# A change to a kernel

A Trainium2 kernel in Tile. Each change is traced through the code before it is run; then its result is given, and at the end why.

## The inputs

From the reference program:

~~~python
D_MODEL = 2048
BATCH = 1
SEQ = 256
DEPTH = 2
RET_HEADS = 8
RET_QK_DIM = D_MODEL // 16
RET_V_DIM = 2 * RET_QK_DIM
RET_QK_WIDTH = RET_HEADS * RET_QK_DIM
RET_V_WIDTH = RET_HEADS * RET_V_DIM
RET_CHUNK = 128
RET_ROT_BASE = 10000.0
SWA_HEAD_DIM = 64
SWA_Q_HEADS = D_MODEL // SWA_HEAD_DIM
SWA_KV_HEADS = 8
SWA_Q_WIDTH = SWA_Q_HEADS * SWA_HEAD_DIM
SWA_KV_WIDTH = SWA_KV_HEADS * SWA_HEAD_DIM
SWA_WINDOW = 128
SWA_BLOCK = 128
IN_SPLITS = (RET_QK_WIDTH, RET_QK_WIDTH, RET_V_WIDTH, RET_V_WIDTH,
             SWA_Q_WIDTH, SWA_KV_WIDTH, SWA_KV_WIDTH, SWA_Q_WIDTH,
             D_MODEL, D_MODEL)
IN_WIDTH = sum(IN_SPLITS)
EPS = 1e-6
kernel_name = "hybrid_retention_swa_sink_adaln"
_drawn_inputs = setup_inputs
def setup_inputs(seed: int = 0) -> dict:
    key = jax.random.key(seed)
    ks = jax.random.split(key, 14)
    d = D_MODEL
    f32 = jnp.float32
    nrm = lambda k, shape: jax.random.normal(k, shape, f32)
    return {
        "x": nrm(ks[0], (BATCH, SEQ, d)),
        "c": nrm(ks[1], (BATCH, d)),
        "norm_w": 1.0 + 0.02 * nrm(ks[2], (DEPTH, d)),
        "ada_w": nrm(ks[3], (DEPTH, d, 3 * d)) * (0.5 * d ** -0.5),
        "ada_b": 0.01 * nrm(ks[4], (DEPTH, 3 * d)),
        "w_in": nrm(ks[5], (DEPTH, d, IN_WIDTH)) * (d ** -0.5),
        "ret_gn_w": 1.0 + 0.02 * nrm(ks[6], (DEPTH, RET_V_WIDTH)),
        "attn_sinks": nrm(ks[7], (DEPTH, SWA_Q_HEADS)),
        "w_ret_o": nrm(ks[8], (DEPTH, RET_V_WIDTH, d)) * (RET_V_WIDTH ** -0.5),
        "w_swa_o": nrm(ks[9], (DEPTH, SWA_Q_WIDTH, d)) * (SWA_Q_WIDTH ** -0.5),
        "w_out": nrm(ks[10], (DEPTH, d, d)) * (d ** -0.5),
        "final_norm_w": 1.0 + 0.02 * nrm(ks[11], (d,)),
    }
def setup_inputs(seed=0):
    import zlib
    import numpy as np
    out = dict(_drawn_inputs(seed))
    spreads = {}
    factors = {'norm_w': 8.0, 'ada_b': 7.167, 'ret_gn_w': 8.0, 'attn_sinks': 8.0, 'final_norm_w': 2.909}
    for name, (base, spread) in spreads.items():
        noise = np.random.default_rng([zlib.crc32(name.encode()), seed]).standard_normal(out[name].shape)
        drawn = base * np.exp(spread * noise) if base else spread * noise
        out[name] = __import__('jax').numpy.asarray(drawn.astype(out[name].dtype))
    for name, factor in factors.items():
        out[name] = (out[name] * factor).astype(out[name].dtype)
    return out
~~~

## The kernel

This version passes the check below.

~~~python
from collections import deque
from contextlib import ExitStack
import numpy as np
import concourse.bass as bass
import concourse.tile as tile
from concourse import mybir
from concourse._compat import with_exitstack
F32 = mybir.dt.float32
F32R = mybir.dt.float32r
AF = mybir.ActivationFunctionType
ALU = mybir.AluOpType
PSUM = bass.MemoryType.PSUM
DRAM = bass.MemoryType.DRAM
P = 128
D = 2048
S = 256
L = 2
KT = D // P
NC = 512
TK = 2
EPS = 1e-6
RH, RD, RV = 8, 128, 256
QH, KVH, HD = 32, 8, 64
NEG = -1e30
SLICES = ((3, 4, 4, 5), (8, 8))
LOOKAHEAD = 3
STEP_BUDGET = 1.4
PE_ONLY = 0.05
RET_CHUNKS = [(kind, g) for g in range(4) for kind in ("qk", "rg", "rv")]
REST = ([("mr", c) for c in range(4)] + [("ro", c) for c in range(4)] + [("sk", 0), ("sv", 0)]
        + [(kind, g) for g in range(4) for kind in ("sq", "sg")] + [("ms", c) for c in range(4)]
        + [("so", c) for c in range(4)] + [("wo", c) for c in range(4)])
SEQ = RET_CHUNKS + REST
IN_SEQ = [c for c in SEQ if c[0] not in ("ro", "so", "wo")]
FEATURE_MAJOR = ("qk", "sq", "sk", "sg")
def column_order():
    off = np.cumsum([0, 1024, 1024, 2048, 2048, 2048, 512, 512, 2048, 2048])
    starts = dict(zip(("rq", "rk", "rv", "rg", "sq", "sk", "sv", "sg", "mr", "ms"), (int(o) for o in off)))
    def halves(base, g):
        first = [np.arange(base + RD * h, base + RD * h + 64) for h in (2 * g, 2 * g + 1)]
        return first + [a + 64 for a in first]
    return [np.concatenate(halves(starts["rq"], c) + halves(starts["rk"], c)) if kind == "qk"
            else starts[kind] + NC * c + np.arange(NC) for kind, c in IN_SEQ]
def slice_bounds(l):
    edges = np.cumsum((0,) + SLICES[l])
    return [(int(a), int(b)) for a, b in zip(edges[:-1], edges[1:])]
def ada_blocks():
    blocks = []
    for l in range(L):
        for s, (k0, k1) in enumerate(slice_bounds(l)):
            feats = np.arange(k0 * P, k1 * P)
            blocks.append((("mod", l, s), l, np.concatenate([feats, D + feats])))
        blocks.append((("gate", l), l, 2 * D + np.arange(D)))
    return blocks
@with_exitstack
def trunk(ctx: ExitStack, tc: tile.TileContext, x, cT, normT, adabT, win, wro, wso, wout, gnT, sinks, fnw,
          cosT, sinT, decayT, swamask, identc, adaw, out):
    nc = tc.nc
    DVE, ACT, PE, POOL, SP = nc.vector, nc.scalar, nc.tensor, nc.gpsimd, nc.sync
    def pool(name, bufs=1, **kw):
        return ctx.enter_context(tc.tile_pool(name=name, bufs=bufs, **kw))
    const, upool, rapool, sigpool = pool("const"), pool("upool"), pool("rapool"), pool("sigpool", 4)
    wpool, small = pool("wpool", 4), pool("small", 2)
    dpool = pool("dpool", space=DRAM)
    pmm, pat = pool("pmm", 2, space=PSUM), pool("pat", space=PSUM)
    def load_const(shape, src, name):
        t = const.tile(shape, F32, name=name)
        ACT.dma_start(out=t, in_=src)
        return t
    free_banks, bank_of = deque(range(4)), {}
    def bank():
        while not free_banks:
            for gen in list(active):
                if turn(gen) is None:
                    active.remove(gen)
        b = free_banks.popleft()
        t = pat.tile([P, 512], F32, name=f"ps{b}")
        bank_of[id(t)] = (b, t)
        return t
    def release(*tiles):
        for t in tiles:
            free_banks.append(bank_of.pop(id(t))[0])
    def banks(n):
        yield from until(lambda: len(free_banks) >= n)
        return [bank() for _ in range(n)]
    def mm(o, lhsT, rhs, start, stop):
        PE.matmul(o, lhsT=lhsT, rhs=rhs, start=start, stop=stop, skip_group_check=True)
    def mm3(o, lh, ll, rh, rl, first, last):
        mm(o, lh, rh, first, False)
        mm(o, lh, rl, False, False)
        mm(o, ll, rh, False, last)
    def tt(o, a, b, op):
        DVE.tensor_tensor(out=o, in0=a, in1=b, op=op)
    def split(hi, lo, src):
        ACT.activation(hi, src, AF.Copy)
        tt(lo, src, hi.bitcast(F32), ALU.subtract)
    def tokens(ps):
        return ps.rearrange("p (t n) -> p t n", t=2)
    def feats(ps):
        return ps.rearrange("p (f s) -> p f s", f=4)
    def act_tiles(source, name):
        return [tuple(source.tile([P, 4, S], F32R, name=f"{name}{part}{c}", bufs=1) for part in "hl") for c in range(4)]
    urgent, waiting, active = deque(), deque(), []
    state = {"width": 2, "credit": 0.0, "ada": None, "ada_left": 0}
    def turn(gen):
        try:
            return next(gen)
        except StopIteration:
            return None
    def run_background(budget):
        state["credit"] = min(state["credit"], 0.0) + budget
        pace[1] += pace[0]
        while pace[1] >= 1.0 and pace[2] not in done:
            pace[1] -= 1.0
            state["credit"] -= ada_turn()
        for _ in range(2):
            if urgent:
                cost = turn(urgent[0])
                if cost is None:
                    urgent.popleft()
                else:
                    state["credit"] -= cost
        while waiting and len(active) < state["width"]:
            active.append(waiting.popleft())
        for gen in list(active):
            if state["credit"] <= 0:
                break
            cost = turn(gen)
            while cost == PE_ONLY:
                cost = turn(gen)
            active.remove(gen)
            if cost is not None:
                active.append(gen)
                state["credit"] -= cost
    def flush():
        while urgent:
            cost = turn(urgent[0])
            if cost is None:
                urgent.popleft()
            elif cost == 0.0:
                for gen in list(active):
                    if turn(gen) is None:
                        active.remove(gen)
                while waiting and len(active) < state["width"]:
                    active.append(waiting.popleft())
    def drain():
        flush()
        while active or waiting:
            while waiting and len(active) < state["width"]:
                active.append(waiting.popleft())
            for gen in list(active):
                if turn(gen) is None:
                    active.remove(gen)
    def until(cond):
        while not cond():
            yield 0.0
    def broadcast_columns(row, cols):
        ps = bank()
        for f in range(4):
            b = small.tile([P, P], F32, name="bcast")
            DVE.tensor_scalar(out=b, in0=ones, scalar1=cols[:, f:f + 1], scalar2=None, op0=ALU.mult)
            mm(ps[:, f * P:(f + 1) * P], b, ident, f == 0, True)
        ACT.activation(row, ps, AF.Copy)
        release(ps)
    c_pad = sigpool.tile([P, D // 2], F32, name="sig"), sigpool.tile([P, D // 2], F32, name="sig")
    for i, t in enumerate(c_pad):
        POOL.memset(t, 0.0)
        SP.dma_start(out=t[0:1, :], in_=cT[i:i + 1, :])
    ident = load_const([P, P], identc, "ident")
    norm_t = load_const([P, L, KT], normT, "norm_t")
    adab_t = load_const([P, L, 48], adabT, "adab_t")
    ones = const.tile([P, P], F32, name="ones")
    DVE.memset(ones, 1.0)
    mhalf = const.tile([P, 2], F32, name="mhalf")
    DVE.memset(mhalf, -0.5)
    c_row = const.tile([P, D], F32, name="c_row")
    for i in range(4):
        ps = bank()
        mm(ps, ones, c_pad[i // 2][:, (i % 2) * NC:(i % 2 + 1) * NC], True, True)
        ACT.activation(c_row[:, i * NC:(i + 1) * NC], ps, AF.Silu)
        release(ps)
    shift = const.tile([P, L, KT], F32, name="shift")
    scale = const.tile([P, L, KT], F32, name="scale")
    gate = const.tile([P, L, KT], F32, name="gate")
    def ada_block(key, l, src):
        nf = src.shape[0]
        part = small.tile([P, 32, 2], F32, name="ada_part")
        for f in range(nf):
            for h in range(2):
                raw = state.get("ada_pool", wpool).tile([P, TK * NC], F32, name="w_raw")
                SP.dma_start(out=raw, in_=src[f, :, h * 1024:(h + 1) * 1024])
                DVE.tensor_tensor_reduce(out=raw, in0=raw, in1=c_row[:, h * 1024:(h + 1) * 1024], scale=1.0, scalar=0.0,
                                         op0=ALU.mult, op1=ALU.add, accum_out=part[:, f, h:h + 1])
                yield 1.25
        tot = small.tile([P, 32], F32, name="ada_tot")
        tt(tot[:, 0:nf], part[:, 0:nf, 0], part[:, 0:nf, 1], ALU.add)
        if key[0] == "gate":
            tt(gate[:, l, :], tot[:, 0:nf], adab_t[:, l, 32:48], ALU.add)
        else:
            k0, k1 = slice_bounds(l)[key[2]]
            n = k1 - k0
            tt(shift[:, l, k0:k1], tot[:, 0:n], adab_t[:, l, k0:k1], ALU.add)
            tt(scale[:, l, k0:k1], tot[:, n:nf], adab_t[:, l, 16 + k0:16 + k1], ALU.add)
            DVE.scalar_tensor_tensor(out=scale[:, l, k0:k1], in0=scale[:, l, k0:k1], scalar=1.0,
                                     in1=norm_t[:, l, k0:k1], op0=ALU.add, op1=ALU.mult)
        yield 0.3
        done.add(key)
    done = set()
    ada_queue = deque()
    pace = [0.0, 0.0, None]
    def ada_turn():
        while ada_queue:
            cost = turn(ada_queue[0])
            if cost is not None:
                return cost
            ada_queue.popleft()
        return 0.0
    def ada_pace(key, steps_left):
        units = 2 * blocks[key].shape[0] + 1
        pace[:] = [units / steps_left, 0.0, key]
    def ada_finish(key):
        while key not in done and ada_turn():
            pass
    weights = {"ro": wro, "so": wso, "wo": wout}
    def source(l, kind, c):
        return weights[kind][l, c] if kind in weights else win[l, IN_SEQ.index((kind, c))]
    def slice_order(l, s):
        return RET_CHUNKS[::-1] if (len(SLICES[l]) - s) % 2 == 0 else RET_CHUNKS
    tasks = []
    for l in range(L):
        tasks += [(l, chunk, k0, k1) for s, (k0, k1) in enumerate(slice_bounds(l)) for chunk in slice_order(l, s)]
        tasks += [(l, chunk, 0, KT) for chunk in REST]
    steps = [(n, k, min(TK, k1 - k)) for n, (l, chunk, k0, k1) in enumerate(tasks) for k in range(k0, k1, TK)]
    progress = {"prep": 0, "step": 0, "task": 0}
    ready = {}
    def prep(upto):
        while progress["prep"] < min(upto, len(steps)):
            i = progress["prep"]
            n, k, nk = steps[i]
            raw = wpool.tile([P, TK * NC], F32, name="w_raw")[:, 0:nk * NC]
            SP.dma_start(out=raw.rearrange("p (k c) -> p k c", k=nk), in_=source(tasks[n][0], *tasks[n][1])[:, k:k + nk, :])
            if tasks[n][1] == ("wo", 3) and k < KT // 2:
                hi = rapool.tile([P, TK * NC], F32R, name=f"ral{k // TK}", bufs=1)
                lo = sigpool.tile([P, TK * NC], F32R, name="sig")
            else:
                hi = wpool.tile([P, TK * NC], F32R, name="w_hi")[:, 0:nk * NC]
                lo = wpool.tile([P, TK * NC], F32R, name="w_lo")[:, 0:nk * NC]
            split(hi, lo, raw)
            ready[i] = (hi, lo)
            progress["prep"] += 1
    def gemm(act, ps=None):
        n = progress["task"]
        l, (kind, c), k0, k1 = tasks[n]
        progress["task"] += 1
        fresh = ps is None
        if fresh:
            ps = pmm.tile([P, 1024], F32, name="ps_mm")
        while progress["step"] < len(steps) and steps[progress["step"]][0] == n:
            i = progress["step"]
            progress["step"] += 1
            ahead = LOOKAHEAD
            if (kind, c) == ("wo", 2):
                ahead += steps[i][1] // (2 * TK)
            prep(i + 1 + ahead)
            hi, lo = ready.pop(i)
            _, k, nk = steps[i]
            for j in range(nk):
                kk = k + j
                ah, al = (a[:, kk % 4, :] for a in act[kk // 4])
                first, last = fresh and kk == k0, kk == k1 - 1
                ks = slice(j * NC, (j + 1) * NC)
                passes = ((ah, hi), (al, hi), (ah, lo))
                if kind in FEATURE_MAJOR:
                    for f in range(4):
                        for m, (a, w) in enumerate(passes):
                            mm(ps[:, f * S:(f + 1) * S], w[:, j * NC + f * P:j * NC + (f + 1) * P], a,
                               first and m == 0 and f % 2 == 0, last and m == 2)
                else:
                    for t in range(2):
                        for m, (a, w) in enumerate(passes):
                            mm(ps[:, t * 512:(t + 1) * 512], a[:, t * P:(t + 1) * P], w[:, ks],
                               first and m == 0, last and m == 2)
            run_background(STEP_BUDGET * nk / TK)
        flush()
        return ps
    def gemm_halves(act, finish):
        n, base = progress["task"], progress["step"]
        progress["task"] += 1
        ps = pmm.tile([P, 1024], F32, name="ps_mm")
        count = KT // TK
        for t in range(2):
            for x in range(count):
                i = base + (x if t == 0 else (x + count // 2) % count)
                prep(min(i + 2 + LOOKAHEAD, base + count) if t == 0 else base + count + (x + 1 if x < count // 2 else 0))
                hi, lo = ready[i]
                for j in range(TK):
                    kk = steps[i][1] + j
                    ah, al = (a[:, kk % 4, t * P:(t + 1) * P] for a in act[kk // 4])
                    for m, (a, w) in enumerate(((ah, hi), (al, hi), (ah, lo))):
                        mm(ps[:, t * NC:(t + 1) * NC], a, w[:, j * NC:(j + 1) * NC],
                           x == 0 and j == 0 and m == 0, x == count - 1 and j == TK - 1 and m == 2)
                if t == 0:
                    run_background(STEP_BUDGET / 2)
            finish(t, ps)
        for i in range(base, base + count):
            ready.pop(i)
        progress["step"] = base + count
    def square_sums(h, sums, n, t):
        junk = bank()
        ACT.activation(junk, h[:, t, :], AF.Square, accum_out=sums[t][:, n:n + 1])
        release(junk)
    def sum_tiles():
        return [small.tile([P, 4], F32, name=f"sums{t}") for t in range(2)]
    def rstd_tokens(sums, t):
        v = small.tile([P, 1], F32, name=f"rs_v{t}")
        DVE.tensor_reduce(out=v, in_=sums[t], axis=mybir.AxisListType.X, op=ALU.add)
        DVE.tensor_scalar(out=v, in0=v, scalar1=1.0 / D, scalar2=EPS, op0=ALU.mult, op1=ALU.add)
        r = small.tile([P, 1], F32, name=f"rs_r{t}")
        POOL.tensor_tensor(out=r, in0=v, in1=mhalf[:, 0:1], op=ALU.pow)
        return r
    def transposed(h, i, ps=None):
        ps = bank() if ps is None else ps
        for j in range(2):
            for t in range(2):
                PE.transpose(ps[:, j * S + t * P:j * S + (t + 1) * P], h[:, t, (2 * i + j) * P:(2 * i + j + 1) * P], ident)
        return ps
    def modulate(l, u_parts, k, src):
        u = small.tile([P, 2, S], F32, name="u32")
        n = src.shape[-1] // S
        for j in range(n):
            ACT.activation(u[:, j, :], src[:, j * S:(j + 1) * S], AF.Identity, bias=shift[:, l, k + j:k + j + 1],
                           scale=scale[:, l, k + j:k + j + 1])
        hi, lo = u_parts[k // 4]
        split(hi[:, k % 4:k % 4 + n, :], lo[:, k % 4:k % 4 + n, :], u[:, 0:n, :])
    late = {}
    keep = {}
    def ret_inputs(pl, g):
        qk, rg, rv = (keep.pop((kind, g)) for kind in ("qk", "rg", "rv"))
        yield from until(lambda: done_heads[0] >= 2 * (g - 1) and (g == 0 or ("ret", g - 1) in keep))
        bc = [P, 2, S]
        made = []
        for src in range(2):
            a = feats(qk)[:, 2 * src:2 * src + 2, :]
            tc_ = pl.tile(bc, F32, name="rot_c", bufs=1)
            tt(tc_, a, late["cos"].unsqueeze(1).broadcast_to(bc), ALU.mult)
            ts_ = pl.tile(bc, F32, name="rot_s", bufs=1)
            tt(ts_, a, late["sin"].unsqueeze(1).broadcast_to(bc), ALU.mult)
            yield 1.2
            r32 = pl.tile(bc, F32, name="rot", bufs=2)
            for j in range(2):
                js = slice(64 * j, 64 * j + 64)
                tt(r32[0:64, j, :], tc_[js, 0, :], ts_[js, 1, :], ALU.subtract)
                tt(r32[64:128, j, :], tc_[js, 1, :], ts_[js, 0, :], ALU.add)
            yield 1.4
            hi = pl.tile(bc, F32R, name="rqh" if src == 0 else "rkh", bufs=2)
            lo = pl.tile(bc, F32R, name="rql" if src == 0 else "rkl", bufs=2)
            split(hi, lo, r32)
            made.append((hi, lo))
            yield 0.6
        yield from until(lambda: done_pv[0] >= 2 * g)
        vh = pl.tile([P, 2, NC], F32R, name="rvh", bufs=1)
        vl = pl.tile([P, 2, NC], F32R, name="rvl", bufs=1)
        split(vh, vl, tokens(rv))
        sg = pl.tile([P, 2, NC], F32, name="rgs", bufs=2)
        ACT.activation(sg, tokens(rg), AF.Silu)
        dec = pl.tile([P, 2, 384], F32, name="dec", bufs=1)
        SP.dma_start(out=dec, in_=decayT[g])
        yield 1.2
        keep["ret", g] = (made, (vh, vl), sg, dec)
    done_heads, done_pv = [0], [0]
    lanes = deque(range(2))
    def ret_head(pl, l, g, j, r_parts):
        yield from until(lambda: ("ret", g) in keep and lanes)
        lane = lanes.popleft()
        def tmp(shape, dtype, name):
            return pl.tile(shape, dtype, name=f"{name}{lane}", bufs=1)
        ((qh, ql), (kh, kl)), (vh, vl), sg, dec = keep["ret", g]
        (ps,) = yield from banks(1)
        for b in (1, 0):
            bs = slice(b * P, (b + 1) * P)
            mm3(ps[:, (1 - b) * S:(2 - b) * S], kh[:, j, bs], kl[:, j, bs], qh[:, j, :], ql[:, j, :], b == 1, True)
        yield PE_ONLY
        s32 = tmp([P, 384], F32, "s32")
        tt(s32, ps[:, P:512], dec[:, j, :], ALU.mult)
        release(ps)
        sh, sl = tmp([P, 384], F32R, "sh"), tmp([P, 384], F32R, "sl")
        split(sh, sl, s32)
        yield 1.0
        (pr,) = yield from banks(1)
        es = slice(j * RV, (j + 1) * RV)
        first = True
        for n, m, b in ((0, 0, slice(P, 2 * P)), (1, 0, slice(2 * P, 3 * P)), (1, 1, slice(0, P))):
            mm3(pr[:, n * RV:(n + 1) * RV], sh[:, b], sl[:, b], vh[:, m, es], vl[:, m, es], first, m == n)
            first = False
        done_pv[0] += 1
        yield PE_ONLY
        st, mv = tmp([P, 2, 6], F32, "bst"), tmp([P, 2, 2], F32, "bmv")
        for n in range(2):
            DVE.bn_stats(out=st[:, n, :], in_=pr[:, n * RV:(n + 1) * RV])
            DVE.bn_aggr(out=mv[:, n, :], in_=st[:, n, :])
        ve = tmp([P, 2], F32, "ve")
        DVE.tensor_scalar(out=ve, in0=mv[:, :, 1], scalar1=EPS, scalar2=None, op0=ALU.add)
        rs = tmp([P, 2], F32, "rs")
        POOL.tensor_tensor(out=rs, in0=ve, in1=mhalf, op=ALU.pow)
        yield 1.1
        nm = tmp([P, 2], F32, "nm")
        DVE.scalar_tensor_tensor(out=nm, in0=mv[:, :, 0], scalar=-1.0, in1=rs, op0=ALU.mult, op1=ALU.mult)
        rn = tmp([P, 2, RV], F32, "rn")
        for n in range(2):
            ACT.activation(rn[:, n, :], pr[:, n * RV:(n + 1) * RV], AF.Identity, bias=nm[:, n:n + 1], scale=rs[:, n:n + 1])
        release(pr)
        yield 0.1
        tt(rn, rn, sg[:, :, es], ALU.mult)
        yield 0.6
        (pt,) = yield from banks(1)
        transposed(rn, 0, pt)
        yield PE_ONLY
        hi, lo = r_parts[g]
        for e in range(2):
            gn = late["gn"][:, l, 4 * g + 2 * j + e:4 * g + 2 * j + e + 1]
            src = pt[:, e * S:(e + 1) * S]
            o = hi[:, 2 * j + e, :]
            ACT.activation(o, src, AF.Copy, scale=gn)
            DVE.scalar_tensor_tensor(out=lo[:, 2 * j + e, :], in0=src, scalar=gn, in1=o.bitcast(F32),
                                     op0=ALU.mult, op1=ALU.subtract)
        release(pt)
        lanes.append(lane)
        done_heads[0] += 1
        yield 1.0
    def k_parts(pl, ps):
        kh = pl.tile([P, KVH, S], F32R, name="skh", bufs=1)
        kl = pl.tile([P, KVH, S], F32R, name="skl", bufs=1)
        a = feats(ps)
        for par in range(2):
            for b in range(2):
                src = a[64 * par:64 * par + 64, 2 * b:2 * b + 2, :]
                hs = slice(4 * b + par, 4 * b + par + 3, 2)
                ACT.activation(kh[0:64, hs, :], src, AF.Copy)
                ACT.activation(kh[64:128, hs, :], src, AF.Copy)
                for o in (0, 64):
                    tt(kl[o:o + 64, hs, :], src, kh[0:64, hs, :].bitcast(F32), ALU.subtract)
                yield 1.3
        keep["sk"] = (kh, kl)
    def sv_parts(pl, ps):
        v = pl.tile([P, 2, KVH, 2, HD], F32R, name="svs", bufs=1)
        for t in range(2):
            src = tokens(ps)[:, t, :].rearrange("p (h d) -> p h d", h=KVH)
            ACT.activation(v[:, t, :, 0, :], src, AF.Copy)
            tt(v[:, t, :, 1, :], src, v[:, t, :, 0, :].bitcast(F32), ALU.subtract)
            yield 0.7
        keep["sv"] = v
    scored, attended = [0], [0]
    def q_parts(pl, g, ps):
        yield from until(lambda: scored[0] >= 2 * g)
        q = pl.tile([P, 8, S], F32R, name="sqs", bufs=1)
        a = feats(ps)
        for b in range(2):
            for par in range(2):
                src = a[64 * par:64 * par + 64, 2 * b:2 * b + 2, :]
                hs = slice(4 * b + par, 4 * b + par + 3, 2)
                ACT.activation(q[0:64, hs, :], src, AF.Copy, scale=HD ** -0.5)
                DVE.scalar_tensor_tensor(out=q[64:128, hs, :], in0=src, scalar=HD ** -0.5,
                                         in1=q[0:64, hs, :].bitcast(F32), op0=ALU.mult, op1=ALU.subtract)
                yield 0.65
        keep["sq", g] = q
    KEYS = (slice(0, P), slice(P, 3 * P))
    def swa_head(pl, l, g, kv, a_parts):
        yield from until(lambda: ("sq", g) in keep and "sk" in keep and "sv" in keep and lanes)
        lane = lanes.popleft()
        def tmp(shape, dtype, name):
            return pl.tile(shape, dtype, name=f"{name}{lane}", bufs=1)
        q, (kh, kl), v, mask = keep["sq", g], keep["sk"], keep["sv"], late["mask"]
        kvh = 2 * g + kv
        p, mx = tmp([P, 4, 384], F32, "sp"), tmp([P, 2, 4], F32, "smx")
        for blk in range(2):
            scores = yield from banks(2)
            for h2, sc in enumerate(scores):
                for i in range(2):
                    lq = q[:, 4 * kv + 2 * h2 + i, blk * P:(blk + 1) * P]
                    mm(sc[:, i * S:(i + 1) * S], lq, kh[:, kvh, :], i == 0, False)
                    mm(sc[:, i * S:(i + 1) * S], lq, kl[:, kvh, :], False, True)
            if blk == 1:
                scored[0] += 1
            yield PE_ONLY
            w = P * (blk + 1)
            for h in range(4):
                i = h % 2
                DVE.tensor_tensor_reduce(out=p[:, h, KEYS[blk]], in0=scores[h // 2][:, i * S:i * S + w], in1=mask[:, KEYS[blk]],
                                         scale=1.0, scalar=NEG, op0=ALU.add, op1=ALU.max, accum_out=mx[:, blk, h:h + 1])
            release(*scores)
            yield 1.6
        hh = slice(4 * kvh, 4 * kvh + 4)
        bc = [P, 2, 4]
        nm = tmp(bc, F32, "snm")
        DVE.scalar_tensor_tensor(out=nm, in0=mx, scalar=-1.0, in1=late["nsink"][:, l, hh].unsqueeze(1).broadcast_to(bc),
                                 op0=ALU.mult, op1=ALU.min)
        es = tmp(bc, F32, "ses")
        tt(es, nm, late["sink"][:, l, hh].unsqueeze(1).broadcast_to(bc), ALU.add)
        yield 0.2
        ACT.activation(es, es, AF.Exp)
        sm = tmp(bc, F32, "ssm")
        for blk in range(2):
            for h in range(4):
                ACT.activation(p[:, h, KEYS[blk]], p[:, h, KEYS[blk]], AF.Exp, bias=nm[:, blk, h:h + 1], scale=1.0,
                               accum_out=sm[:, blk, h:h + 1])
            yield 1.9
        rc = tmp(bc, F32, "src")
        tt(rc, sm, es, ALU.add)
        DVE.reciprocal(out=rc, in_=rc)
        for h in range(4):
            ACT.activation(p[:, h, KEYS[0]], p[:, h, KEYS[0]], AF.Copy, scale=rc[:, 0, h:h + 1])
        tt(p[:, :, KEYS[1]], p[:, :, KEYS[1]], rc[:, 1, :].unsqueeze(2).broadcast_to([P, 4, 2 * P]), ALU.mult)
        yield 1.5
        yield from until(lambda: attended[0] >= 2 * g)
        if kv == 0:
            keep["a32", g] = pl.tile([P, 4, S], F32, name="a32", bufs=1)
        yield from until(lambda: ("a32", g) in keep)
        a32 = keep["a32", g]
        for blk, keys in ((0, (0,)), (1, (1, 2))):
            po = None
            for n, c0 in enumerate(keys):
                (pt,) = yield from banks(1)
                for h in range(4):
                    PE.transpose(pt[:, h * P:(h + 1) * P], p[:, h, c0 * P:(c0 + 1) * P], ident)
                yield PE_ONLY
                ph, plo = tmp([P, 512], F32R, "ph"), tmp([P, 512], F32R, "pl")
                split(ph, plo, pt)
                release(pt)
                yield 0.7
                if po is None:
                    (po,) = yield from banks(1)
                lv = v[:, max(c0 - 1, 0), kvh, :, :]
                for m, part in enumerate((ph, plo)):
                    mm(po, lv, part, n == 0 and m == 0, n == len(keys) - 1 and m == 1)
                yield PE_ONLY
            low = pl.tile([64, 4, P], F32, name="atmp", bufs=1)
            pv = po.rearrange("p (h s) -> p h s", h=4)
            ACT.activation(low, pv[64:128], AF.Copy)
            for par in range(2):
                tt(a32[64 * par:64 * par + 64, 2 * kv:2 * kv + 2, blk * P:(blk + 1) * P],
                   pv[0:64, par::2, :], low[:, par::2, :], ALU.add)
            release(po)
            yield 0.8
        lanes.append(lane)
        done.add(("pv", l, g, kv))
        if all(("pv", l, g, i) in done for i in range(2)):
            yield from until(lambda: ("sg", g) in keep)
            tt(a32, a32, feats(keep.pop(("sg", g))), ALU.mult)
            split(*a_parts[g], a32)
            attended[0] += 2
            yield 2.4
    def gate_tile(kind, c, ps, func):
        t = sigpool.tile([P, 1024], F32, name="sig")
        ACT.activation(t, ps, func)
        keep[kind, c] = t
    def merge_first(c, ps):
        y = keep.pop(("mr", c))
        tt(y, ps, y, ALU.mult)
        state["credit"] -= 1.2
        SP.dma_start(out=y1d[c], in_=tokens(y))
    def merge_second(pl, c, ps, m_parts):
        yield from until(lambda: c == 0 or ("merged", c - 1) in keep)
        y1 = pl.tile([P, 1024], F32, name="stage", bufs=2)
        SP.dma_start(out=tokens(y1), in_=y1d[c])
        y = keep.pop(("ms", c))
        tt(y, ps, y, ALU.mult)
        tt(y, y, y1, ALU.add)
        yield 2.4
        for i in range(2):
            (pt,) = yield from banks(1)
            transposed(tokens(y), i, pt)
            yield PE_ONLY
            hi, lo = m_parts[c]
            split(hi[:, 2 * i:2 * i + 2, :], lo[:, 2 * i:2 * i + 2, :], pt.rearrange("p (f s) -> p f s", f=2))
            release(pt)
            yield 0.7
        keep["merged", c] = True
    hres = [dpool.tile([P, 2, NC], F32, name=f"hres{c}") for c in range(4)]
    y1d = [dpool.tile([P, 2, NC], F32, name=f"y1d{c}") for c in range(4)]
    blocks = dict(zip([b[0] for b in ada_blocks()], adaw))
    def ada_enqueue(key):
        ada_queue.append(ada_block(key, key[1], blocks[key]))
    for key in [b[0] for b in ada_blocks() if b[0][:2] == ("mod", 0)]:
        ada_enqueue(key)
    for key in [("gate", 0), ("mod", 1, 0), ("mod", 1, 1), ("gate", 1)]:
        ada_enqueue(key)
    def xpart(c):
        return x.rearrange("(t p) d -> p t d", p=P)[:, :, c * NC:(c + 1) * NC]
    def lift(s, n):
        k0, k1 = slice_bounds(0)[s]
        made = []
        for k in range(k0 + n, min(k0 + n + 2, k1)):
            ps = bank()
            for t in range(2):
                PE.transpose(ps[:, t * P:(t + 1) * P], xt[k // 4][:, t, (k % 4) * P:(k % 4 + 1) * P], ident)
            made.append((k, ps))
        return made
    with tc.tile_pool(name="start", bufs=1) as sp, tc.tile_pool(name="adaraw", bufs=8) as state["ada_pool"]:
        xt = [sp.tile([P, 2, NC], F32, name=f"x{c}") for c in range(4)]
        sums = sum_tiles()
        for _ in range(4):
            ada_turn()
        for c in range(4):
            SP.dma_start(out=xt[c], in_=xpart(c))
            for t in range(2):
                square_sums(xt[c], sums, c, t)
        r = [rstd_tokens(sums, t) for t in range(2)]
        def normalise(c):
            for t in range(2):
                ACT.activation(xt[c][:, t, :], xt[c][:, t, :], AF.Copy, scale=r[t])
        normalise(0)
        first = lift(0, 0) + lift(0, 2)
        for _ in range(4 * SLICES[0][0] - 6):
            ada_turn()
        prep(1)
        ada_finish(("mod", 0, 0))
        late["gn"] = load_const([P, L, KT], gnT, "gn_t")
        late["cos"] = load_const([P, S], cosT, "cos_t")
        late["sin"] = load_const([P, S], sinT, "sin_t")
        late["mask"] = load_const([P, 384], swamask, "mask_t")
        sk = const.tile([P, L, QH], F32, name="sink_t")
        SP.dma_start(out=sk, in_=sinks.rearrange("l h -> (l h)").partition_broadcast(P))
        late["sink"] = sk
        late["nsink"] = const.tile([P, L, QH], F32, name="nsink_t")
        DVE.tensor_scalar(out=late["nsink"], in0=sk, scalar1=-1.0, scalar2=None, op0=ALU.mult)
        u_parts = act_tiles(upool, "u")
        for k, ps in first:
            modulate(0, u_parts, k, ps[:, 0:S])
            release(ps)
        for c in range(1, 4):
            normalise(c)
        accs = {}
        def sliced(l, s, n):
            chunk = slice_order(l, s)[n]
            ps = gemm(u_parts, held_ps.pop(chunk, None))
            if s + 1 < len(SLICES[l]) and n >= len(RET_CHUNKS) - 2:
                held_ps[chunk] = ps
            elif chunk not in accs:
                kind, g = chunk
                src = sigpool if kind == "rv" else rapool
                nm = "sig" if kind == "rv" else f"ra{'h' if kind == 'qk' else 'l'}{g}"
                accs[chunk] = src.tile([P, 1024], F32, name=nm, **({} if kind == "rv" else {"bufs": 1}))
                ACT.activation(accs[chunk], ps, AF.Copy)
            else:
                tt(accs[chunk], ps, accs[chunk], ALU.add)
                state["credit"] -= 1.2
        held_ps = {}
        for s in range(len(SLICES[0]) - 1):
            ada_pace(("mod", 0, s + 1), 10 * -(-SLICES[0][s] // TK) - 1)
            for n in range(len(RET_CHUNKS)):
                sliced(0, s, n)
                if n == 9:
                    ada_finish(("mod", 0, s + 1))
                if n == 10:
                    for i in range(0, SLICES[0][s + 1], 2):
                        for k, ps in lift(s + 1, i):
                            modulate(0, u_parts, k, ps[:, 0:S])
                            release(ps)
    del state["ada_pool"]
    for l in range(L):
        done_heads[0] = done_pv[0] = scored[0] = attended[0] = 0
        keep.clear()
        with tc.tile_pool(name=f"ret{l}", bufs=1) as pl:
            if l > 0:
                accs = {}
                held = [pl.tile([P, 4, S], F32, name="rgs", bufs=2).rearrange("p f s -> p (f s)") for _ in range(2)]
                ada_finish(("mod", l, 0))
                u_parts = act_tiles(upool, "u")
                for i in range(8):
                    ps = transposed(h[i // 2], i % 2)
                    if i < 4:
                        modulate(l, u_parts, 2 * i, ps)
                    else:
                        ACT.activation(held[(i - 4) // 2][:, (i % 2) * 512:(i % 2 + 1) * 512], ps, AF.Copy)
                    release(ps)
                ada_pace(("mod", l, 1), 10 * SLICES[l][0] // TK - 1)
                for n in range(len(RET_CHUNKS)):
                    sliced(l, 0, n)
                    if n == 9:
                        ada_finish(("mod", l, 1))
                    if n == 10:
                        for i in range(4):
                            modulate(l, u_parts, 8 + 2 * i, held[i // 2][:, (i % 2) * 512:(i % 2 + 1) * 512])
            pace[0] = 0.0
            state["width"] = 3
            r_parts = [None] * 4
            def group_inputs(g):
                yield from ret_inputs(pl, g)
                r_parts[g] = tuple(rapool.tile([P, 4, S], F32R, name=f"ra{part}{g}", bufs=1) for part in "hl")
            for n, chunk in enumerate(RET_CHUNKS):
                sliced(l, len(SLICES[l]) - 1, n)
                keep[chunk] = accs[chunk]
                if chunk[0] == "rv":
                    g = chunk[1]
                    waiting.append(group_inputs(g))
                    for j in range(2):
                        waiting.append(ret_head(pl, l, g, j, r_parts))
            pace[:] = [0.2, 0.0, None]
            for c in range(4):
                ps = gemm(u_parts)
                gate_tile("mr", c, ps, AF.Sigmoid)
            drain()
            pace[0] = 0.45
            for c in range(4):
                ps = gemm(r_parts)
                merge_first(c, ps)
            drain()
        with tc.tile_pool(name=f"swa{l}", bufs=1) as pl:
            a_parts = act_tiles(rapool, "ra")
            urgent.append(k_parts(pl, gemm(u_parts)))
            urgent.append(sv_parts(pl, gemm(u_parts)))
            pace[0] = 0.25
            for g in range(4):
                ps = gemm(u_parts)
                urgent.append(q_parts(pl, g, ps))
                for kv in range(2):
                    waiting.append(swa_head(pl, l, g, kv, a_parts))
                ps = gemm(u_parts)
                gate_tile("sg", g, ps, AF.Silu)
            for c in range(4):
                ps = gemm(u_parts)
                gate_tile("ms", c, ps, AF.Sigmoid)
            drain()
        with tc.tile_pool(name=f"out{l}", bufs=1) as pl:
            m_parts = act_tiles(pl, "m")
            state["width"] = 3
            for c in range(4):
                ps = gemm(a_parts)
                waiting.append(merge_second(pl, c, ps, m_parts))
            drain()
            ada_finish(("gate", l))
            last = l == L - 1
            h = [rapool.tile([P, 2, NC], F32, name=f"rah{c}", bufs=1) for c in range(4)]
            sums = sum_tiles()
            if last:
                fn = pl.tile([P, D], F32, name="fn")
                SP.dma_start(out=fn, in_=fnw.partition_broadcast(P))
            for c in range(4):
                cs = slice(c * NC, (c + 1) * NC)
                bc = [P, 2, NC]
                res = pl.tile(bc, F32, name="stage", bufs=2)
                SP.dma_start(out=res, in_=xpart(c) if l == 0 else hres[c])
                gr = pl.tile([P, NC], F32, name="gr", bufs=2)
                broadcast_columns(gr, gate[:, l, 4 * c:4 * c + 4])
                def residual(t, ps, c=c, gr=gr, res=res):
                    o = h[c][:, t, :]
                    tt(o, ps[:, t * NC:(t + 1) * NC], gr, ALU.mult)
                    tt(o, o, res[:, t, :], ALU.add)
                    square_sums(h[c], sums, c, t)
                    if not last:
                        SP.dma_start(out=hres[c][:, t, :], in_=o)
                    if c < 3:
                        if last:
                            tt(o, o, fn[:, c * NC:(c + 1) * NC], ALU.mult)
                        return
                    r = rstd_tokens(sums, t)
                    for i in (0, 3, 1, 2) if last else range(4):
                        o = h[i][:, t, :]
                        if last and i == 3:
                            DVE.scalar_tensor_tensor(out=o, in0=o, scalar=r, in1=fn[:, i * NC:(i + 1) * NC],
                                                     op0=ALU.mult, op1=ALU.mult)
                        elif i % 2 == 0:
                            DVE.tensor_scalar(out=o, in0=o, scalar1=r, scalar2=None, op0=ALU.mult)
                        else:
                            ACT.activation(o, o, AF.Copy, scale=r)
                        if last:
                            SP.dma_start(out=out[t * P:(t + 1) * P, i * NC:(i + 1) * NC], in_=o)
                if c < 3:
                    ps = gemm(m_parts)
                    for t in range(2):
                        residual(t, ps)
                else:
                    gemm_halves(m_parts, residual)
def tables():
    half = RD // 2
    inv = (np.float32(1.0) / (np.float32(10000.0) ** np.linspace(0.0, 1.0, half, dtype=np.float32))).astype(np.float32)
    ang = (np.arange(S, dtype=np.float32)[None, :] * inv[:, None]).astype(np.float32)
    cos = np.cos(ang.astype(np.float64)).astype(np.float32)
    sin = np.sin(ang.astype(np.float64)).astype(np.float32)
    gamma = 1.0 - 2.0 ** (-5.0 - np.arange(RH, dtype=np.float64))
    i = np.arange(P)
    rel = i[None, :] - i[:, None]
    dec = np.zeros((4, P, 2, 384))
    for h in range(RH):
        diag = np.where(rel >= 0, gamma[h] ** np.maximum(rel, 0), 0.0)
        off = gamma[h] ** (P + rel)
        dec[h // 2, :, h % 2, :] = np.concatenate([diag, diag, off], axis=1)
    dec *= RD ** -0.5
    q, k = i[:, None], np.arange(2 * P)[None, :]
    first = np.where(q >= i[None, :], 0.0, NEG)
    dist = q + P - k
    second = np.where((dist >= 0) & (dist < P), 0.0, NEG)
    return dict(cosT=np.concatenate([cos, cos]), sinT=np.concatenate([sin, sin]), decayT=dec.astype(np.float32),
                swamask=np.concatenate([first, second], axis=1).astype(np.float32), identc=np.eye(P, dtype=np.float32))
def columns(a, *lead):
    a = np.asarray(a).reshape(*lead, -1, P)
    return np.moveaxis(a, -1, 0)
def chunked(w, cols):
    w = np.asarray(w)
    return np.stack([np.stack([rows(w[l][:, c]) for c in cols]) for l in range(L)])
def rows(w):
    return w.reshape(KT, P, -1).transpose(1, 0, 2)
ARGS = ["x", "cT", "normT", "adabT", "win", "wro", "wso", "wout", "gnT", "sinks", "fnw",
        "cosT", "sinT", "decayT", "swamask", "identc"]
def kernel(**inputs):
    import concourse.bacc as bacc
    from concourse.bass_utils import run_bass_kernel_spmd
    plain = [np.arange(NC * c, NC * (c + 1)) for c in range(4)]
    ada_w = np.asarray(inputs["ada_w"])
    ada = [ada_w[l][:, cols].T.reshape(-1, P, D) for _, l, cols in ada_blocks()]
    host = dict(
        x=np.asarray(inputs["x"])[0],
        cT=np.asarray(inputs["c"]).reshape(2, D // 2),
        normT=columns(inputs["norm_w"], L),
        adabT=columns(inputs["ada_b"], L),
        win=chunked(inputs["w_in"], column_order()),
        wro=chunked(inputs["w_ret_o"], plain),
        wso=chunked(inputs["w_swa_o"], plain),
        wout=chunked(inputs["w_out"], plain),
        gnT=columns(inputs["ret_gn_w"], L),
        sinks=np.asarray(inputs["attn_sinks"]),
        fnw=np.asarray(inputs["final_norm_w"]),
        **tables(),
    )
    names = ARGS + [f"ada{i}" for i in range(len(ada))]
    host.update({f"ada{i}": a for i, a in enumerate(ada)})
    nc = bacc.Bacc("TRN2", target_bir_lowering=False, num_devices=1)
    arrays, args = {}, []
    for name in names:
        a = np.ascontiguousarray(host[name])
        arrays[f"in_{name}"] = a
        args.append(nc.dram_tensor(f"in_{name}", a.shape, mybir.dt.from_np(a.dtype), kind="ExternalInput").ap())
    out = nc.dram_tensor("out_0", (S, D), F32, kind="ExternalOutput").ap()
    with tile.TileContext(nc) as tc:
        trunk(tc, *args[:len(ARGS)], args[len(ARGS):], out)
    res = run_bass_kernel_spmd(nc, [arrays], core_ids=[0])
    return res.results[0]["out_0"].reshape(1, S, D)
~~~

## The check

Each version is built for the chip and then run in the instruction-level simulator with its race detector on. The run must end, and the outputs must be finite and agree with the reference within bounds. A version can fail by a data race, a semaphore race, a deadlock, NaN or inf, wrong values, a read of memory that it has not written, or a refusal by the build. The simulator fills memory that was never written with NaN and refuses most reads of bytes that still belong to an earlier tile. Tile gives a tile its slot at its first write; tiles of one tag take their slots in the order in which the code first writes them, while other ready work may be reordered; a deadlock over slots is found when the kernel is built.

## Change 1, to the kernel above

~~~diff
--- before.py
+++ after.py
@@ -49,12 +49,13 @@
     for l in range(L):
         for s, (k0, k1) in enumerate(slice_bounds(l)):
             feats = np.arange(k0 * P, k1 * P)
-            blocks.append((("mod", l, s), l, np.concatenate([feats, D + feats])))
+            both = np.stack([feats.reshape(-1, P), D + feats.reshape(-1, P)], axis=1)
+            blocks.append((("mod", l, s), l, both.reshape(-1)))
         blocks.append((("gate", l), l, 2 * D + np.arange(D)))
     return blocks
 @with_exitstack
-def trunk(ctx: ExitStack, tc: tile.TileContext, x, cT, normT, adabT, win, wro, wso, wout, gnT, sinks, fnw,
-          cosT, sinT, decayT, swamask, identc, adaw, out):
+def trunk(ctx: ExitStack, tc: tile.TileContext, x, c2, earlyc, latec, win, wro, wso, wout, sinks, fnw, decayT,
+          adaw, out):
     nc = tc.nc
     DVE, ACT, PE, POOL, SP = nc.vector, nc.scalar, nc.tensor, nc.gpsimd, nc.sync
     def pool(name, bufs=1, **kw):
@@ -63,10 +64,6 @@
     wpool, small = pool("wpool", 4), pool("small", 2)
     dpool = pool("dpool", space=DRAM)
     pmm, pat = pool("pmm", 2, space=PSUM), pool("pat", space=PSUM)
-    def load_const(shape, src, name):
-        t = const.tile(shape, F32, name=name)
-        ACT.dma_start(out=t, in_=src)
-        return t
     free_banks, bank_of = deque(range(4)), {}
     def bank():
         while not free_banks:
@@ -165,10 +162,11 @@
     c_pad = sigpool.tile([P, D // 2], F32, name="sig"), sigpool.tile([P, D // 2], F32, name="sig")
     for i, t in enumerate(c_pad):
         POOL.memset(t, 0.0)
-        SP.dma_start(out=t[0:1, :], in_=cT[i:i + 1, :])
-    ident = load_const([P, P], identc, "ident")
-    norm_t = load_const([P, L, KT], normT, "norm_t")
-    adab_t = load_const([P, L, 48], adabT, "adab_t")
+        SP.dma_start(out=t[0:1, :], in_=c2[i:i + 1, :])
+    early = const.tile([P, P + 4 * L * KT], F32, name="early")
+    ident = early[:, 0:P]
+    norm_t = early[:, P:P + L * KT].rearrange("p (l k) -> p l k", l=L)
+    adab_t = early[:, P + L * KT:].rearrange("p (l k) -> p l k", l=L)
     ones = const.tile([P, P], F32, name="ones")
     DVE.memset(ones, 1.0)
     mhalf = const.tile([P, 2], F32, name="mhalf")
@@ -182,28 +180,27 @@
     shift = const.tile([P, L, KT], F32, name="shift")
     scale = const.tile([P, L, KT], F32, name="scale")
     gate = const.tile([P, L, KT], F32, name="gate")
+    nwb = const.tile([P, L, KT], F32, name="nwb")
     def ada_block(key, l, src):
-        nf = src.shape[0]
-        part = small.tile([P, 32, 2], F32, name="ada_part")
-        for f in range(nf):
-            for h in range(2):
-                raw = state.get("ada_pool", wpool).tile([P, TK * NC], F32, name="w_raw")
-                SP.dma_start(out=raw, in_=src[f, :, h * 1024:(h + 1) * 1024])
-                DVE.tensor_tensor_reduce(out=raw, in0=raw, in1=c_row[:, h * 1024:(h + 1) * 1024], scale=1.0, scalar=0.0,
-                                         op0=ALU.mult, op1=ALU.add, accum_out=part[:, f, h:h + 1])
-                yield 1.25
-        tot = small.tile([P, 32], F32, name="ada_tot")
-        tt(tot[:, 0:nf], part[:, 0:nf, 0], part[:, 0:nf, 1], ALU.add)
         if key[0] == "gate":
-            tt(gate[:, l, :], tot[:, 0:nf], adab_t[:, l, 32:48], ALU.add)
+            cols = [(gate[:, l, k:k + 1], adab_t[:, l, 32 + k:33 + k], 1.0) for k in range(KT)]
         else:
             k0, k1 = slice_bounds(l)[key[2]]
-            n = k1 - k0
-            tt(shift[:, l, k0:k1], tot[:, 0:n], adab_t[:, l, k0:k1], ALU.add)
-            tt(scale[:, l, k0:k1], tot[:, n:nf], adab_t[:, l, 16 + k0:16 + k1], ALU.add)
-            DVE.scalar_tensor_tensor(out=scale[:, l, k0:k1], in0=scale[:, l, k0:k1], scalar=1.0,
-                                     in1=norm_t[:, l, k0:k1], op0=ALU.add, op1=ALU.mult)
-        yield 0.3
+            cols = []
+            for k in range(k0, k1):
+                cols += [(shift[:, l, k:k + 1], adab_t[:, l, k:k + 1], 1.0),
+                         (scale[:, l, k:k + 1], nwb[:, l, k:k + 1], norm_t[:, l, k:k + 1])]
+        part = small.tile([P, 32], F32, name="ada_part")
+        for f in range(0, len(cols), 2):
+            for h in range(2):
+                for i in (f, f + 1):
+                    dst, init, factor = cols[i]
+                    raw = state.get("ada_pool", wpool).tile([P, TK * NC], F32, name="w_raw")
+                    SP.dma_start(out=raw, in_=src[i, :, h * 1024:(h + 1) * 1024])
+                    DVE.tensor_tensor_reduce(out=raw, in0=raw, in1=c_row[:, h * 1024:(h + 1) * 1024], scale=factor,
+                                             scalar=part[:, i:i + 1] if h else init, op0=ALU.mult, op1=ALU.add,
+                                             accum_out=dst if h else part[:, i:i + 1])
+                    yield 1.25
         done.add(key)
     done = set()
     ada_queue = deque()
@@ -216,7 +213,7 @@
             ada_queue.popleft()
         return 0.0
     def ada_pace(key, steps_left):
-        units = 2 * blocks[key].shape[0] + 1
+        units = 2 * blocks[key].shape[0]
         pace[:] = [units / steps_left, 0.0, key]
     def ada_finish(key):
         while key not in done and ada_turn():
@@ -598,6 +595,8 @@
     with tc.tile_pool(name="start", bufs=1) as sp, tc.tile_pool(name="adaraw", bufs=8) as state["ada_pool"]:
         xt = [sp.tile([P, 2, NC], F32, name=f"x{c}") for c in range(4)]
         sums = sum_tiles()
+        SP.dma_start(out=early, in_=earlyc)
+        DVE.scalar_tensor_tensor(out=nwb, in0=adab_t[:, :, 16:32], scalar=1.0, in1=norm_t, op0=ALU.add, op1=ALU.mult)
         for _ in range(4):
             ada_turn()
         for c in range(4):
@@ -610,14 +609,13 @@
                 ACT.activation(xt[c][:, t, :], xt[c][:, t, :], AF.Copy, scale=r[t])
         normalise(0)
         first = lift(0, 0) + lift(0, 2)
-        for _ in range(4 * SLICES[0][0] - 6):
-            ada_turn()
+        ada_finish(("mod", 0, 0))
         prep(1)
-        ada_finish(("mod", 0, 0))
-        late["gn"] = load_const([P, L, KT], gnT, "gn_t")
-        late["cos"] = load_const([P, S], cosT, "cos_t")
-        late["sin"] = load_const([P, S], sinT, "sin_t")
-        late["mask"] = load_const([P, 384], swamask, "mask_t")
+        lates = const.tile([P, L * KT + 2 * S + 384], F32, name="lates")
+        SP.dma_start(out=lates, in_=latec)
+        late["gn"] = lates[:, 0:L * KT].rearrange("p (l k) -> p l k", l=L)
+        late["cos"], late["sin"] = lates[:, L * KT:L * KT + S], lates[:, L * KT + S:L * KT + 2 * S]
+        late["mask"] = lates[:, L * KT + 2 * S:]
         sk = const.tile([P, L, QH], F32, name="sink_t")
         SP.dma_start(out=sk, in_=sinks.rearrange("l h -> (l h)").partition_broadcast(P))
         late["sink"] = sk
@@ -790,8 +788,8 @@
     first = np.where(q >= i[None, :], 0.0, NEG)
     dist = q + P - k
     second = np.where((dist >= 0) & (dist < P), 0.0, NEG)
-    return dict(cosT=np.concatenate([cos, cos]), sinT=np.concatenate([sin, sin]), decayT=dec.astype(np.float32),
-                swamask=np.concatenate([first, second], axis=1).astype(np.float32), identc=np.eye(P, dtype=np.float32))
+    return dict(cos=np.concatenate([cos, cos]), sin=np.concatenate([sin, sin]), decay=dec.astype(np.float32),
+                mask=np.concatenate([first, second], axis=1).astype(np.float32), ident=np.eye(P, dtype=np.float32))
 def columns(a, *lead):
     a = np.asarray(a).reshape(*lead, -1, P)
     return np.moveaxis(a, -1, 0)
@@ -800,27 +798,26 @@
     return np.stack([np.stack([rows(w[l][:, c]) for c in cols]) for l in range(L)])
 def rows(w):
     return w.reshape(KT, P, -1).transpose(1, 0, 2)
-ARGS = ["x", "cT", "normT", "adabT", "win", "wro", "wso", "wout", "gnT", "sinks", "fnw",
-        "cosT", "sinT", "decayT", "swamask", "identc"]
+ARGS = ["x", "c2", "earlyc", "latec", "win", "wro", "wso", "wout", "sinks", "fnw", "decayT"]
 def kernel(**inputs):
     import concourse.bacc as bacc
     from concourse.bass_utils import run_bass_kernel_spmd
     plain = [np.arange(NC * c, NC * (c + 1)) for c in range(4)]
     ada_w = np.asarray(inputs["ada_w"])
     ada = [ada_w[l][:, cols].T.reshape(-1, P, D) for _, l, cols in ada_blocks()]
+    table = tables()
     host = dict(
         x=np.asarray(inputs["x"])[0],
-        cT=np.asarray(inputs["c"]).reshape(2, D // 2),
-        normT=columns(inputs["norm_w"], L),
-        adabT=columns(inputs["ada_b"], L),
+        c2=np.asarray(inputs["c"]).reshape(2, D // 2),
+        earlyc=np.concatenate([table["ident"]] + [columns(inputs[n], L).reshape(P, -1) for n in ("norm_w", "ada_b")], axis=1),
+        latec=np.concatenate([columns(inputs["ret_gn_w"], L).reshape(P, -1)] + [table[n] for n in ("cos", "sin", "mask")], axis=1),
         win=chunked(inputs["w_in"], column_order()),
         wro=chunked(inputs["w_ret_o"], plain),
         wso=chunked(inputs["w_swa_o"], plain),
         wout=chunked(inputs["w_out"], plain),
-        gnT=columns(inputs["ret_gn_w"], L),
         sinks=np.asarray(inputs["attn_sinks"]),
         fnw=np.asarray(inputs["final_norm_w"]),
-        **tables(),
+        decayT=table["decay"],
     )
     names = ARGS + [f"ada{i}" for i in range(len(ada))]
     host.update({f"ada{i}": a for i, a in enumerate(ada)})
~~~

### Trace

Step 1. Hunks in order.
- `ada_blocks`: rows of a "mod" block alternate shift k, scale k.
- `trunk` signature and `ARGS`: `c2`, `earlyc`, `latec` replace cT, norm, ada bias, gn, cos, sin, mask, identity.
- `load_const` removed, with its ACT DMAs.
- `early` [128, 256] in `const`; `ident`, `norm_t`, `adab_t` become views.
- `nwb` [128, 2, 16] added in `const`.
- `ada_block`: `part` is [P, 32], `ada_tot` is gone, `scale=factor` and `scalar=` may be [P,1] columns, `accum_out` goes to `part`, then straight into shift, scale or gate.
- `ada_pace`: units lose the 1.
- Start block: `early` DMA and `nwb` are issued on entry; `ada_finish` comes before `prep(1)`.
- `lates` [128, 928] carries gn, cos, sin, mask.
- Host: `tables` keys and packing.

Step 2. Row order. For layer 0, slice 0 (k 0..2), `feats.reshape(-1, P)` is [3,128]. The stack on axis 1 gives [3,2,128], flattened to 768 columns in the order shift0, scale0, shift1, scale1, shift2, scale2. `.T.reshape(-1, P, D)` gives 6 row blocks. The kernel's `cols` list appends shift then scale for each k, so `src[i]` matches `cols[i]` for i = 0, 1 and 5. Slice 3 (k 11..15) gives 10 blocks. Layer 1 slices give 16. Gate is still 2D + arange, 16 blocks against 16 `cols`. All counts are even, so `(f, f + 1)` never overruns, and `part[:, i]` stays below 32.

Step 3. Packed widths. `early` is P + 4*L*KT = 128 + 128 = 256. The host gives 128 + 2*16 + 2*48 = 256. `norm_t` is columns 128..159, l=2, k=16, and `columns(...,L)` is [P,2,16], so the order is l then k. `adab_t` is 160..255, l=2, k=48. `lates` is 32 + 512 + 384 = 928. The host gives 32 + 256 + 256 + 384, with cos and sin [128,256] after the concatenation of two 64-row halves. The slices 0:32, 32:288, 288:544 and 544:928 match that order. All parts are float32. The dimensions agree.

Step 4. Is `ident` or another view read before `early` is written? Between the allocation and `SP.dma_start(out=early, in_=earlyc)` the code runs `ones`, `mhalf`, and the `c_row` loop. That loop reads only `ones` and `c_pad`. `broadcast_columns`, `lift`, and `transposed` run later. `nwb` is computed in the line after the DMA, and Tile supplies the wait on it. The first `ada_turn()` follows both.

Step 5. Same question for `lates`. The first reader of cos or sin is `ret_inputs`, of mask `swa_head`, of gn `ret_head`; all are created in the later loop over `l`. Names in use are `late["gn"]`, `late["cos"]`, `late["sin"]`, `late["mask"]`, all still set. No remaining line calls `load_const` or uses `normT`, `gnT`, `cosT`. The trunk's parameter order equals `ARGS`, with `adaw, out` last.

Step 6. Arithmetic of the reduction. The old value was (sum + b + 1) * norm. The new h=0 trip yields part = nwb + norm * sum0, with `nwb` = (b + 1) * norm. The h=1 trip yields norm * sum1 + part. The total is norm * sum + (b + 1) * norm, which is equal. This needs `scalar` to be the start of the reduction and `scale` to multiply only the product. The softmax call, `scale=1.0, scalar=NEG, op0=ALU.add, op1=ALU.max`, uses `scalar` as the start of a max, which fits. Shift: factor 1.0, start b, then part: sum + b. Gate is the same with 32 + k. Only fp32 rounding changes.

Step 7. Operand legality. A [P,1] operand read per partition is a legal Vector scalar, and two in one instruction must share a dtype, by the Trainium skill's page on VectorE. Here `factor`, `init` and `part` are all fp32 in SBUF at partition 0. Some calls mix the immediate 1.0 with a pointer. Whether this builder call takes a column for `scale` is not decided by printed lines; it is the one open point. Both stream inputs start at partition 0, so no cross-quadrant hazard arises.

Step 8. Does the h=1 instruction read a stale `part`? The order on DVE for f=0 is part0, part1, then the reader of part0, then the reader of part1. A back-to-back read of a fresh [P,1] value would be stale without a wait. Here one DVE instruction intervenes and Tile also tracks the read-after-write on `part`. For scale, `dst` is a different tile from `init`, so nothing aliases.

Step 9. Completion bookkeeping. `done.add(key)` now follows the last `yield 1.25`. Slice 0 has 12 yields; turn 13 exhausts the generator, pops it, and runs the first unit of ("mod",0,1), returning 1.25. `ada_finish` then sees the key. The old code likewise added the key on the turn after its final yield. For ("gate",1) the queue empties, `ada_turn` returns 0.0, and the key is already in `done`. A paced stage that falls short is closed by `ada_finish` at n == 9, before `modulate` at n == 10.

Step 10. Slots. Raw tiles come from `adaraw` (8) during the start block and from `wpool` afterwards, one per turn, each written and consumed inside the turn. Moving `prep(1)` after `ada_finish` touches `wpool` only, so no cycle arises. `part` has 2 slots and blocks run one after another. The last layer-0 "mod" block is finished inside the start block, and a unit begun on ("gate",0) leaves only `part` in `small`, which outlives it. Space: `early` is 1024 bytes against 512+128+384, `lates` 3712 against 128+1024+1024+1536, `nwb` adds 128, and `part` and `tot` shrink by 128 and 128 per slot. There is no growth.

Step 11. Removed ACT DMAs: their data now arrives by SP DMAs, and consumers get waits on the new tiles. `early` has one writer and no rewrite, so reads on PE and DVE do not conflict.

Step 12. Weighing. No data, slot or value fault was found. The riskiest new access is the column passed as `scale` together with a column `scalar`; the legality of two same-dtype [P,1] fp32 scalars supports it, and the algebra of step 6 closes the values. The residual risk is a build refusal. A pass is forecast.

Verdict before the run: it passes the check (chance of passing: 82 in 100).

### Result

The version passed the check.

## Why change 1 passed

A near version read memory that it had not written, or went out of bounds:

~~~text
RuntimeError: Attempt to read data for sbuf tensor early_87 (id: 8) accessed memory that's uninitialized
~~~

From that version to this one:

~~~diff
--- before.py
+++ after.py
@@ -596,9 +596,8 @@
         xt = [sp.tile([P, 2, NC], F32, name=f"x{c}") for c in range(4)]
         sums = sum_tiles()
-        for n in range(4):
+        SP.dma_start(out=early, in_=earlyc)
+        DVE.scalar_tensor_tensor(out=nwb, in0=adab_t[:, :, 16:32], scalar=1.0, in1=norm_t, op0=ALU.add, op1=ALU.mult)
+        for _ in range(4):
             ada_turn()
-            if n == 0:
-                SP.dma_start(out=early, in_=earlyc)
-                DVE.scalar_tensor_tensor(out=nwb, in0=adab_t[:, :, 16:32], scalar=1.0, in1=norm_t, op0=ALU.add, op1=ALU.mult)
         for c in range(4):
             SP.dma_start(out=xt[c], in_=xpart(c))
~~~

The new `ada_block` hands `init` to the reduction as the `scalar` operand. The first `ada_turn()` therefore already reads `adab_t[:, l, k:k + 1]`, a view of `early`. The old block read `adab_t` only after all its partial sums.

The first writer of those bytes must come before that turn. In the passing version `SP.dma_start(out=early, in_=earlyc)` and the `nwb` instruction both stand before `for _ in range(4): ada_turn()`. Tile orders a read after the writes already traced, so the reduction waits for the DMA. The scale column's read of `nwb` in the second turn is covered too.

The near version placed both lines under `if n == 0:`, after `ada_turn()`. Its first turn, f=0, h=0, i=0, read column 0 of `adab_t`. No write of `early` had been traced, so there was nothing to wait for. The message names `early_87` as uninitialized. It does not name the reader, which is likely this `DVE.tensor_tensor_reduce`. From the second turn on, the `early` DMA and `nwb` were already traced.

The rule comes from the code order and the message: a tile's write must be issued in program order before its first read. The readers of `ident`, which are `lift`, `transposed`, `swa_head` and `broadcast_columns`, come later in both versions.

The trace in hindsight. The forecast was right. Step 4 decided it: "The first `ada_turn()` follows both" names the line order that the near version broke. It did not say that the first turn reads `adab_t` through `init`; step 6 supplies that. Step 12 ranked the column passed as `scale` as the riskiest access, while the near run shows the order of `early` as the fragile place. Step 7 left open whether the builder takes a column for `scale`; the pass settles that it does in build and simulator. The reading of `scalar` as the start value in step 6 was inferred from the softmax call, and the matching outputs support it. Neither is shown on a chip.

To carry over. When a reduction takes its start value from a constant tile instead of adding it afterwards, find the first trip that now reads that tile and check that its load and any derived tile are issued before it.
